# A change to a kernel

A Trainium2 kernel in raw Bass. Each change is traced through the code before it is run; then its result is given, and at the end why.

## The inputs

From the reference program:

~~~python
D_MODEL = 1024
BATCH = 1
SEQ = 256
DEPTH = 2
CTX_LEN = 256
GRID_W = 64
MIX_WIDTH = D_MODEL
A_WIDTH = MIX_WIDTH // 2
A_GROUPS = 4
A_GROUP_CH = A_WIDTH // A_GROUPS
A_CHUNK = 128
NA_HEADS = 8
NA_HEAD_DIM = (MIX_WIDTH - A_WIDTH) // NA_HEADS
NA_WIDTH = NA_HEADS * NA_HEAD_DIM
NA_WIN_ROWS = 8
NA_WIN_COLS = 16
O_NA_Q = 2 * A_WIDTH
O_NA_K = O_NA_Q + NA_WIDTH
O_NA_V = O_NA_K + NA_WIDTH
AB_IN_WIDTH = O_NA_V + NA_WIDTH
FN_WIDTH = MIX_WIDTH // 2
FN_GROUPS = 4
FN_GROUP_CH = FN_WIDTH // FN_GROUPS
GLA_HEADS = 4
GLA_VAL_WIDTH = MIX_WIDTH - FN_WIDTH
GLA_KEY_WIDTH = GLA_VAL_WIDTH // 2
GLA_DK = GLA_KEY_WIDTH // GLA_HEADS
GLA_DV = GLA_VAL_WIDTH // GLA_HEADS
GLA_LOW_RANK = 16
GLA_GATE_TEMP = 16.0
GLA_CHUNK = 64
O_Q = FN_WIDTH
O_K = O_Q + GLA_KEY_WIDTH
O_V = O_K + GLA_KEY_WIDTH
O_G = O_V + GLA_VAL_WIDTH
O_A = O_G + GLA_VAL_WIDTH
CD_IN_WIDTH = O_A + 2 * GLA_LOW_RANK
FFN_HIDDEN = -(-8 * D_MODEL // (3 * 256)) * 256
ROPE_BASE = 10000.0
RMS_EPS = 1e-6
def setup_inputs(seed=0):
    out = dict(first_inputs(seed))
    for name, value in second_inputs(seed + 1).items():
        if name != "x":
            out[name + "_2"] = value
    return out
def setup_inputs(seed=0):
    import zlib
    import numpy as np
    out = dict(_drawn_inputs(seed))
    spreads = {}
    factors = {'ab_sgu_norm_w': 4.17,
     'ab_sgu_b': 4.471,
     'ab_rel_bias': 4.228,
     'cd_decay_b_fwd': 5.575,
     'cd_decay_b_bwd': 6.329,
     'cd_head_norm_w': 4.107,
     'ev_ckv_gain_2': 6.802,
     'ev_sinks_2': 52.553,
     'od_pe_k_2': 37.632,
     'od_pe_v_2': 4.453}
    for name, (base, spread) in spreads.items():
        noise = np.random.default_rng([zlib.crc32(name.encode()), seed]).standard_normal(out[name].shape)
        drawn = base * np.exp(spread * noise) if base else spread * noise
        out[name] = jnp.asarray(drawn.astype(out[name].dtype))
    for name, factor in factors.items():
        out[name] = (out[name] * factor).astype(out[name].dtype)
    return out
~~~

## The kernel

This version passes the check below. Parts that the changes do not touch are left out, as marked.

~~~python
from contextlib import ExitStack
import math
import numpy as np
import concourse.bass as bass
from concourse import mybir
F32 = mybir.dt.float32
U32 = mybir.dt.uint32
F32R = mybir.dt.float32r
ALU = mybir.AluOpType
ACT = mybir.ActivationFunctionType
AX_X = mybir.AxisListType.X
P = 128
D = 1024
DC = D // P
SEQ = 256
CTX = 256
TT = SEQ + CTX
# ... lines 18 to 21 left out
NEG = -1e30
# ... lines 23 to 25 left out
TILES = 16
SLOT = TILES * P
RING = 6
# ... lines 29 to 44 left out
N_SMALL = _at
N_EARLY = COL["final_norm_w"][0]
ARENA = 25440
PASSES = 2
# ... lines 49 to 60 stand in the diff
FFN_AT = [SLOTS_ADA + 10 + 4]
FFN_AT.append(FFN_AT[0] + SLOTS_FFN + 8 + 4 + 4)
FFN_AT.append(FFN_AT[1] + SLOTS_FFN + 8 + 4 + 4 + 4)
HIGH_AHEAD, LOW_AHEAD = 3, 2
N_SLOTS = SLOTS_ADA + 10 + 4 + SLOTS_FFN + 8 + 4 + SLOTS_FFN + 8 + 4 + 8 + SLOTS_FFN + 7 + 4 + 4 + 8 + SLOTS_MOE
class Tally:
    def __init__(self):
        self.count, self.per, self.i = {}, {}, None
    def up(self, name, n=1):
        self.count[name] = self.count.get(name, 0) + n
        v = self.count[name]
        return v + self.i * self.per[name] if self.i is not None and name in self.per else v
    def enter(self, i, per):
        self.i, self.per, self.before = i, per, dict(self.count)
# ... lines 75 to 80 left out
def build(nc, stream, ada_stream, c_rows, small, x_t, ctx_t, mem_t, ab_bias, sgu, t5_bias, band_bias, cmp_bias, out):
    with ExitStack() as ctx:
        def sb(name, cols, dt=F32):
            return ctx.enter_context(nc.sbuf_tensor(name, [P, cols], dt))
        sems = {}
        def sem(name):
            if name not in sems:
                sems[name] = ctx.enter_context(nc.semaphore(name))
            return sems[name]
        with ExitStack() as plain:
            ring, hs, arena = (plain.enter_context(nc.sbuf_tensor(name, [P, cols], F32)) for name, cols in (
# ... lines 92 to 94 left out
        ring_part, hs_part = sb("ring_part", RING * SLOT, F32R), sb("h_part", DC * TT, F32R)
        arena_part = sb("arena_part", ARENA, F32R)
        xs = sb("x_stream", DC * TT)
        consts = sb("consts", N_SMALL)
        mod = sb("mod", 2 * 48 * 2)
        mod_scale = sb("mod_scale", 2 * 2 * DC * 2)
        silu_c = sb("silu_c", 2 * DC)
        rstd = sb("rstd", TT)
# ... lines 103 to 105 left out
        PS = [ctx.enter_context(nc.psum_tensor(f"bank{i}", [P, 512], F32)) for i in range(BANKS)]
        xv = xs[:, :].rearrange("p (c t) -> p c t", c=DC)
        hv = hs[:, :].rearrange("p (c t) -> p c t", c=DC)
        h_part = hs_part[:, :].rearrange("p (c t) -> p c t", c=DC)
        modv = mod[:, :].rearrange("p (l n s) -> p l n s", l=2, n=48)
# ... lines 111 to 116 left out
        def area(at, cols, pattern=None, **dims):
            assert at + cols <= ARENA, (at, cols)
            v = arena[:, at:at + cols]
            return v.rearrange(pattern, **dims) if pattern else v
        def part_area(at, cols, pattern=None, **dims):
            v = arena_part[:, at:at + cols]
            return v.rearrange(pattern, **dims) if pattern else v
        def shift(l, m, c, s):
            return modv[:, l, 24 * m + c, s:s + 1]
        def gain(l, m, c, s):
            return modv[:, l, 24 * m + 16 + c, s:s + 1]
        T5, BAND, CMPB = ARENA - 6656, ARENA - 2560, ARENA - 512
# ... lines 129 to 132 left out
        AT = T5 - 3 * STEP - 2048 - 1024 - 144
        pt_buf = [area(AT + 3 * STEP + 512 * i, 512) for i in range(4)]
        pt_cmp = [[area(AT + 3 * STEP + 2048 + 512 * t + 256 * u, 256) for u in range(2)] for t in range(2)]
        att_stats = area(AT + 3 * STEP + 3072, 144, "p (i k n) -> p i k n", i=3, k=3)
# ... lines 137 to 145 stand in the diff
        qT = area(4096, 2048, "p (c t) -> p c t", c=4)
# ... lines 147 to 156 stand in the diff
        act_high = part_area(6144, 2048, "p (f t) -> p f t", f=FB)
        down_acc = area(8192, 4096, "p (c t) -> p c t", c=DC)
        silu_buf = [area(12288 + 512 * i, 512) for i in range(2)]
        slot_high = [part_area(13312 + SLOT * i, SLOT) for i in range(2)]
        GA = 0
        def ga(cols, pattern=None, **dims):
# ... lines 163 to 252 left out
        def full(b):
            return sem(f"bank_full{b}")
        def free(b):
            return sem(f"bank_free{b}")
# ... lines 257 to 270 left out
            def next_bank(self):
                b = self.round % BANKS
                self.round += 1
                return self.fill(b)
# ... lines 275 to 291 left out
            def emptied(self):
                return self._nth(self.turn - 1)
            def filled(self):
                return self._nth(self.turn - 1) + 1
            def freed(self, turn):
                return free(self._turn(turn)[0]), self._nth(turn) + 1
# ... lines 298 to 347 left out
        def products(book, w, n_out, rhs, cols, kc=DC, ready=None):
# ... lines 349 to 361 left out
                            m.then_inc(sem("slots_used"), 1)
# ... lines 363 to 371 left out
                        m.then_inc(sem("slots_used"), 1)
                m.then_inc(full(b), 1)
        def token_products(book, w, lhs, tiles, n=2, cols=512):
            parts = w.slots(n)
            per = SLOT // cols
            for t in range(tiles):
                b = book.next_bank()
                book.eng.wait_ge(free(b), book.emptied())
                for k in range(DC):
                    s, j = k // per, k % per
                    m = nc.tensor.matmul(PS[b][:, 0:cols], lhs(k, t), parts[s][:, j * cols:(j + 1) * cols],
                                         start=k == 0, stop=k == DC - 1)
                    if j == 0 and ((s == 0 and t == 0) or (s > 0 and t == tiles - 1)):
                        m.then_inc(sem("slots_used"), 1)
                m.then_inc(full(b), 1)
        def sum_pe(book, name, at, cols, chunks=DC):
            b = book.next_bank()
            book.eng.wait_ge(free(b), book.emptied())
            for c in range(chunks):
                if name:
                    book.eng.wait_ge(sem(name), book.up(name))
                m = nc.tensor.matmul(PS[b][:, 0:cols], ones, at(c), start=c == 0, stop=c == chunks - 1)
            m.then_inc(full(b), 1)
        def root_act(book, cols, eps_at, n=D, to=None):
# ... lines 396 to 398 left out
            nc.scalar.activation(to, PS[b][:, 0:cols], ACT.Sqrt, bias=small_at("eps")[:, eps_at:eps_at + 1],
                                 scale=1.0 / n).then_inc(free(b), 1)
        def root_dve(book, cols, to=None):
            to = rstd[:, 0:cols] if to is None else to
            book.turn += 1
# ... lines 404 to 413 stand in the diff
            for c in range(DC):
                for s in range(sides):
                    t = slice(SEQ * s, SEQ * (s + 1))
                    book.eng.wait_ge(sem("scaled"), book.up("scaled"))
                    nc.scalar.activation(hv[:, c, t], hv[:, c, t], ACT.Identity, bias=shift(l, m, c, s))\
                        .then_inc(sem("h_ready"), 1)
        def rms_dve(book, l, m, sides, rooted=False):
            if not rooted:
                root_dve(book, SEQ * sides)
            for c in range(DC):
                for s in range(sides):
                    t = slice(SEQ * s, SEQ * (s + 1))
                    nc.vector.scalar_tensor_tensor(hv[:, c, t], xv[:, c, t], scalev[:, l, m, c, s:s + 1],
                                                   rstd[:, t], ALU.mult, ALU.mult).then_inc(sem("scaled"), 1)
        def residual_dve(book, l, m, sides, between=None):
            for c in range(DC):
                b = book.next_bank()
                book.eng.wait_ge(full(b), book.filled())
                for s in range(sides):
                    t = slice(SEQ * s, SEQ * (s + 1))
                    last = nc.vector.scalar_tensor_tensor(xv[:, c, t], PS[b][:, t], gain(l, m, c, s), xv[:, c, t],
                                                          ALU.mult, ALU.add)
                last.then_inc(free(b), 1)
                if between:
                    between(c)
# ... lines 439 to 447 left out
        def ln_act(book, n):
# ... lines 449 to 453 left out
                nc.scalar.activation(sqv[:, c, X2], xv[:, c, X2], ACT.Square).then_inc(sem("squared"), 1)
            root_act(book, SEQ, 1)
            for c in range(DC):
                book.eng.wait_ge(sem("scaled"), book.up("scaled"))
                nc.scalar.activation(xv[:, c, X2], xv[:, c, X2], ACT.Identity,
                                     bias=small_at("ln_b")[:, n * DC + c:n * DC + c + 1]).then_inc(sem("ln_ready"), 1)
        def ln_residual_dve(book, between=None):
# ... lines 461 to 467 left out
        def round_dve(book, high, value):
            nc.vector.tensor_copy(high, value).then_inc(sem("rounded"), 1)
            book.eng.wait_ge(sem("rounded"), book.up("rounded"))
        def low_dve(low, value, high):
            return nc.vector.tensor_tensor(low, value, high.bitcast(F32), ALU.subtract)
        def split_slot(book, n, i, used=None, per=RING):
            if used is not None:
                book.eng.wait_ge(sem("slots_used"), used if i is None else used + i * per)
            landed = 16 * (n // RING + 1)
            book.eng.wait_ge(sem(f"slot_landed{n % RING}"), landed if i is None else landed + i * (16 * per // RING))
# ... lines 478 to 494 stand in the diff
                    if c < DC:
                        nc.vector.scalar_tensor_tensor(hv[:, c, t], xv[:, c, t], scalev[:, l, m, c, s:s + 1],
                                                       rstd[:, t], ALU.mult, ALU.mult).then_inc(sem("scaled"), 1)
                for s in range(sides):
                    t = slice(SEQ * s, SEQ * (s + 1))
                    if c:
# ... lines 501 to 507 stand in the diff
            b = book.next_bank()
            book.eng.wait_ge(full(b), book.filled())
            nc.scalar.activation(mean[:, :], PS[b][:, X2], ACT.Identity, scale=1.0 / D).then_inc(free(b), 1)
            for c in range(DC):
                book.eng.wait_ge(sem("centred"), book.up("centred"))
                nc.scalar.activation(sqv[:, c, X2], xv[:, c, X2], ACT.Square).then_inc(sem("squared"), 1)
            root_act(book, SEQ, 1)
            biases = [small_at("ln_b")[:, n * DC + c:n * DC + c + 1] for c in range(DC)]
            for c in range(DC):
                book.eng.wait_ge(sem("scaled"), book.up("scaled"))
                nc.scalar.activation(in_high[:, c, X2], xv[:, c, X2], ACT.Identity, bias=biases[c])                    .then_inc(sem("in_high"), 1)
            for c in range(DC):
                book.eng.wait_ge(sem("in_split"), book.up("in_split"))
                nc.scalar.activation(xv[:, c, X2], xv[:, c, X2], ACT.Identity, bias=biases[c])                    .then_inc(sem("ln_ready"), 1)
        def ln_dve(book, n, split=False):
            book.turn += 1
            book.eng.wait_ge(*book.freed(book.turn - 1))
            for c in range(DC):
                nc.vector.tensor_tensor(xv[:, c, X2], xv[:, c, X2], mean[:, :], ALU.subtract)                    .then_inc(sem("centred"), 1)
            book.up("centred", DC)
            root_dve(book, SEQ)
            for c in range(DC + split):
                if c < DC:
                    nc.vector.scalar_tensor_tensor(xv[:, c, X2], xv[:, c, X2],
                                                   small_at("ln_g")[:, n * DC + c:n * DC + c + 1], rstd[:, X2],
                                                   ALU.mult, ALU.mult).then_inc(sem("scaled"), 1)
                if c and split:
                    book.eng.wait_ge(sem("in_high"), book.up("in_high"))
# ... lines 536 to 554 stand in the diff
                for _ in range(2):
                    pair.append(book.next_bank())
                    book.eng.wait_ge(free(pair[-1]), book.emptied())
                for k in range(DC):
                    book.eng.wait_ge(sem("in_split"), book.up("in_split"))
# ... lines 560 to 590 left out
        def ffn_block_dve(book, cols, nf, n, i, ahead, between=None):
# ... lines 592 to 619 left out
        def ffn_pe(book, w, low, cols):
# ... lines 621 to 628 left out
            ffn_block_pe(book, w, low, cols, FFN_REST)
        def ffn_act(book, cols):
            with nc.scalar.Fori(0, FFN_LOOPS) as i:
                book.enter(i, 16, {})
# ... lines 633 to 647 stand in the diff
            with nc.vector.Fori(0, FFN_LOOPS) as i:
                book.enter(i, 16, {"rounded": FB + SLOTS_BLOCK})
                ffn_block_dve(book, cols, FB, FFN_AT[j], i, SLOTS_BLOCK + 2, in_loop)
# ... lines 651 to 668 left out
        def score_at(n, cols, skip=0):
# ... lines 670 to 678 left out
        def attention_pe(book, steps):
            turned, outs = {}, []
# ... lines 681 to 836 left out
        def step(a, units, n, seg, scale, outs, extra=0, gate=None, mask=None, sink=None, joint=False, keep=None,
                 halves=True, copy_dve=False):
# ... lines 839 to 992 left out
        def _(pe):
# ... lines 994 to 998 left out
            def h_ready(sides):
                def ready(k):
                    pe.wait_ge(sem("h_ready"), bk.up("h_ready", sides))
                return ready
# ... lines 1003 to 1005 left out
            def out_products(mixed, sides, outs, kc=DC):
                for taken in outs:
                    pe.wait_ge(*bk.freed(taken))
                products(bk, w, DC, lambda k: mixed(k), SEQ * sides, kc)
# ... lines 1010 to 1018 left out
                        m.then_inc(sem("slots_used"), 1)
# ... lines 1020 to 1023 left out
            for c in range(DC):
                pe.wait_ge(sem("squared"), bk.up("squared"))
# ... lines 1026 to 1032 left out
            for n in range(TILES):
                columns, rows = PS[b][:, 2 * n:2 * n + 2], ada_row[0:2, n * P:(n + 1) * P]
                if n == 0:
                    nc.tensor.matmul(columns, rows, ident[0:2, 0:2], start=True, stop=True)
# ... lines 1037 to 1046 stand in the diff
                b = bk.next_bank()
                pe.wait_ge(free(b), bk.emptied())
                for t in range(4):
                    m = nc.tensor.matmul(PS[b][:, t * P:(t + 1) * P], v_tok[:, t, g * P:(g + 1) * P], sgu_w[:, g, :],
                                         start=True, stop=True)
# ... lines 1052 to 1061 stand in the diff
            marks["cd_normed"] = bk.count["h_ready"]
            products(bk, w, 2, h_x, SEQ)
            products(bk, w, 2, h_all, TT)
            products(bk, w, 4, h_x, SEQ)
# ... lines 1066 to 1068 left out
            low = small_at("w_lowrank", "p (c n) -> p c n", c=DC)
# ... lines 1070 to 1242 left out
                products(bk, w, 4, x_x, SEQ, ready=lambda k: pe.wait_ge(sem("ln_ready"), bk.up("ln_ready")))
# ... lines 1244 to 1253 left out
            products(bk, w, 12, x_x, SEQ, ready=lambda k: pe.wait_ge(sem("ln_ready"), bk.up("ln_ready")))
# ... lines 1255 to 1266 left out
                        m.then_inc(sem("slots_used"), 1)
# ... lines 1268 to 1294 left out
            pe.wait_ge(sem("ln_ready"), bk.up("ln_ready", 8))
# ... lines 1296 to 1357 left out
                            m.then_inc(sem("slots_used"), 1)
# ... lines 1359 to 1388 left out
                                m.then_inc(sem("slots_used"), 1)
# ... lines 1390 to 1423 left out
        def _(act):
            bk = Book(act)
            def to(dst, func=ACT.Copy, rows=slice(0, P), cols=TT, scale=1.0):
                b = bk.next_bank()
                act.wait_ge(full(b), bk.filled())
                nc.scalar.activation(dst, PS[b][rows, 0:cols], func, scale=scale).then_inc(free(b), 1)
            act.wait_ge(sem("small_landed"), 16)
            nc.scalar.activation(silu_c[:, :], small_at("c2"), ACT.Silu).then_inc(sem("silu_c_ready"), 1)
            act.wait_ge(sem("x_landed"), 32)
            squares_act(bk, TT, lambda c: None)
            root_act(bk, TT, 0)
            b = bk.next_bank()
            act.wait_ge(full(b), bk.filled())
            for j in range(4):
# ... lines 1438 to 1461 stand in the diff
                act.wait_ge(sem("act_step"), bk.up("act_step"))
            nc.scalar.activation(stats[:, 20:24], stats[:, 16:20], ACT.Sqrt, bias=small_at("eps")[:, 0:1],
# ... lines 1464 to 1478 stand in the diff
            for g in range(4):
# ... lines 1480 to 1565 left out
            def cross(n):
# ... lines 1567 to 1569 left out
                bk.turn += DC
                if n == 1:
                    ln_act_split(bk, n)
                else:
                    ln_act(bk, n)
            bk.up("in_split", 2 * DC)
            cross(1)
            ffn_act(bk, SEQ)
            ln_act(bk, 2)
            for c in range(8):
# ... lines 1580 to 1598 left out
            def split_high(n, i=None):
# ... lines 1600 to 1602 left out
                where, high = moe_slot(n)
# ... lines 1604 to 1660 left out
        def _(dve):
            bk = Book(dve)
            def to(dst, rows=slice(0, P), cols=TT):
                b = bk.next_bank()
                dve.wait_ge(full(b), bk.filled())
                nc.vector.tensor_copy(dst, PS[b][rows, 0:cols]).then_inc(free(b), 1)
# ... lines 1667 to 1672 left out
                                               nw[:, l, :, 0:sides], ALU.add, ALU.mult).then_inc(sem("mod_ready"), 1)
                dve.wait_ge(sem("mod_ready"), 2 * l + m + 1)
            def with_bias(values, biases):
                nc.vector.tensor_tensor(values, values, biases, ALU.add).then_inc(sem("dve_step"), 1)
                dve.wait_ge(sem("dve_step"), bk.up("dve_step"))
            ada_bv = ada_b.rearrange("p (l n s) -> p l n s", l=2, n=48)
            def ada_chunk(chunk, rows, junk, l, n, sides):
                if sides == 2:
                    if bk.count.get("junk_written"):
                        dve.wait_ge(sem("junk_written"), bk.count["junk_written"])
                    bk.up("junk_written")
                    nc.vector.scalar_tensor_tensor(junk, chunk, 1.0, rows[:, 1, :], ALU.mult, ALU.mult,
                                                   accum_out=modv[:, l, n, 1:2]).then_inc(sem("junk_written"), 1)
                nc.vector.scalar_tensor_tensor(chunk, chunk, 1.0, rows[:, 0, :], ALU.mult, ALU.mult,
                                               accum_out=modv[:, l, n, 0:1]).then_inc(sem("chunk_used"), 1)
            def first_chunks(begin, end):
                for k in range(begin, end):
                    l, n = ADA_FIRST[k]
                    dve.wait_ge(sem(f"chunk_landed{k % FIRST_RING}"), 16 * (k // FIRST_RING + 1))
                    ada_chunk(chunks_first[k % FIRST_RING], rows_first, junk_first, l, n, 2)
            def late_chunk(k):
                l, n = (ADA_OUT + ADA_LOOP + ADA_REST)[k]
                dve.wait_ge(sem(f"late_landed{k % LATE_RING}"), 16 * (k // LATE_RING + 1))
                ada_chunk(chunks_late[k % LATE_RING], rows_late, junk_late, l, n, 2 if n < 16 else 1)
# ... lines 1697 to 1699 left out
            dve.wait_ge(full(b), bk.filled())
            nc.vector.tensor_tensor(mod[:, 0:32], PS[b][:, 0:32], ada_b[:, 0:32], ALU.add).then_inc(free(b), 1)
# ... lines 1702 to 1724 stand in the diff
            for g in range(4):
                b = bk.next_bank()
                dve.wait_ge(full(b), bk.filled())
                in4 = PS[b][:, :].rearrange("p (t q) -> p t q", t=4)
                nc.vector.scalar_tensor_tensor(
                    gate_tmp.rearrange("p (t q) -> p t q", t=4), in4, small_at("sgu_norm_w")[:, g:g + 1],
                    sgu_b[:, g:g + 1, :].broadcast_to([P, 4, P]), ALU.mult, ALU.add).then_inc(free(b), 1)
# ... lines 1732 to 1746 stand in the diff
                    for s in range(sides):
                        t = slice(SEQ * s, SEQ * (s + 1))
                        ins = nc.vector.scalar_tensor_tensor(xv[:, c, t], down_acc[:, c, t], gain(l, 1, c, s),
# ... lines 1750 to 1771 stand in the diff
            bk.turn += 4 + 2 + 2 + 4
            for t in range(4):
                to(v_gla[:, t, :])
            to(lowT[0:32, :], rows=slice(0, 32))
# ... lines 1776 to 1935 left out
            dve.wait_ge(sem("ln_ready"), 2 * DC)
# ... lines 1937 to 2109 left out
            acc_residual(moe_acc)
            ln_dve(bk, 5)
# ... lines 2112 to 2138 stand in the diff
                    .then_inc(sem(f"late_landed{k % LATE_RING}"), 16)
            pool.wait_ge(sem("h_ready"), marks["cd_normed"])
            pool.dma_start(xv[:, :, SEQ:TT], mem_t.rearrange("p (c t) -> p c t", c=DC)).then_inc(sem("mem_landed"), 16)
            for taken in marks["cd_done"]:
                pool.wait_ge(*taken)
            pool.dma_start(area(T5, 4096), t5_bias).then_inc(sem("bias_landed"), 16)
# ... lines 2145 to 2152 left out
        def _(sp):
            def load(n, i=None, per=0, at=None):
                v = n - RING + 2
                if i is not None:
                    v = v + i * per
                if n >= RING:
                    sp.wait_ge(sem("slots_used"), v)
# ... lines 2160 to 2165 stand in the diff
            groups = before // RING
            with nc.sync.Fori(0, groups - 1) as i:
                for n in range(RING, 2 * RING):
                    load(n, i, RING, at=n + i * RING)
# ... lines 2170 to 2174 left out
            sp.wait_ge(sem("passes_known"), 1)
# ... lines 2176 to 2181 left out
            sp.wait_ge(sem("ln_ready"), LN_EVENTS)
# ... lines 2183 to 2193 left out
        f, before = slice(512 * b, 512 * b + 512), slice(512 * b - 512, 512 * b)
# ... lines 2195 to 2280 left out
    for name, (at, w) in COL.items():
# ... lines 2282 to 2285 left out
    c_rows = np.broadcast_to(np.concatenate([i["c"][0], i["c_ctx"]])[None, :], (P, 2 * D))
# ... lines 2287 to 2289 left out
    tiles = [_by_row(i["ada_w"][0][:, 0:2048]), _by_column(w[:, 0:512]), _by_row(w[:, 512:1024]),
             _by_column(w[:, 1024:2048]), _by_row(w[:, 2048:2560])]
# ... lines 2292 to 2322 left out
    flat, at = stream.transpose(0, 2, 1, 3), 0
# ... lines 2324 to 2333 left out
    ab_bias = np.where(ok, rb, np.float32(NEG)).reshape(8, 2, P, SEQ).transpose(2, 0, 1, 3).reshape(P, -1)
    sgu = np.concatenate([i["ab_sgu_w"][0].transpose(2, 0, 1).reshape(P, -1),
                          np.broadcast_to(i["ab_sgu_b"][0].reshape(1, -1), (P, 512))], 1)
# ... lines 2337 to 2348 left out
def kernel(**inputs):
# ... lines 2350 to 2354 left out
    for name, a in zip(_NAMES, arrays):
        given[f"in_{name}"] = a
        args.append(nc.dram_tensor(f"in_{name}", a.shape, F32, kind="ExternalInput").ap())
# ... lines 2358 to 2361 left out
~~~

## The check

Each version is built for the chip and then run in the instruction-level simulator with its race detector on. The run must end, and the outputs must be finite and agree with the reference within bounds. A version can fail by a data race, a semaphore race, a deadlock, NaN or inf, wrong values, a read of memory that it has not written, or a refusal by the build. The simulator fills memory that was never written with NaN and refuses most reads of bytes that still belong to an earlier tile.

## Change 1, to the kernel above

~~~diff
--- before.py
+++ after.py
@@ -49,12 +49,15 @@
 MB = FE // P // FB
 LN_EVENTS = 6 * DC
 SLOTS_ADA = 16 * DC // TILES
-ADA_FIRST = [(0, n) for n in range(16, 48)]
-ADA_OUT = [(1, n) for n in range(12)]
-ADA_LOOP = [(1, n) for n in range(16, 46)]
-ADA_REST = [(1, n) for n in (12, 13, 14, 15, 46, 47)]
+ADA_FIRST = [(0, n) for n in range(16, 40)]
+ADA_OUT = [(1, n) for n in range(7, 15)]
+LOOP_TWO, LOOP_ONE = 3, 6
+ADA_LOOP = [divmod(40 + LOOP_TWO * i + j, 48) if j < LOOP_TWO else (1, 16 + LOOP_ONE * i + j - LOOP_TWO)
+            for i in range(5) for j in range(LOOP_TWO + LOOP_ONE)]
+ADA_REST = [(1, n) for n in (15, 46, 47)]
 ADA_CHUNKS = ADA_FIRST + ADA_OUT + ADA_LOOP + ADA_REST
-FIRST_RING, LATE_RING = 4, 3
+FIRST_RING, LATE_RING = 3, 3
+AB_AT = SLOTS_ADA
 SLOTS_FFN = FC * 3 * DC // TILES
 SLOTS_MOE = EXPERTS * (FE // P) * 3 * DC // TILES
 SLOTS_EXPERT = SLOTS_MOE // EXPERTS
@@ -137,9 +140,9 @@
         sqv = area(0, DC * TT, "p (c t) -> p c t", c=DC)
         ada_row = area(4096, 2048)
         CHUNK = 1024
-        rows_first, rows_late = (area(at, 2048, "p (s k) -> p s k", s=2) for at in (11264, 17920))
-        junk_first, junk_late = area(13312, CHUNK), area(19968, CHUNK)
-        chunks_first = [area(14336 + CHUNK * i, CHUNK) for i in range(FIRST_RING)]
+        rows_first, rows_late = (area(at, 2048, "p (s k) -> p s k", s=2) for at in (20320, 17920))
+        junk_first, junk_late = area(10240, CHUNK), area(19968, CHUNK)
+        chunks_first = [area(22368 + CHUNK * i, CHUNK) for i in range(FIRST_RING)]
         chunks_late = [area(20992 + CHUNK * i, CHUNK) for i in range(LATE_RING)]
         uT = area(0, 2048, "p (g t) -> p g t", g=4)
         v_tok = area(2048, 2048, "p (t c) -> p t c", t=4)
@@ -147,10 +150,16 @@
         kT = area(6144, 2048, "p (c t) -> p c t", c=4)
         v_att = area(8192, 2048, "p (t c) -> p t c", t=4)
         gate_tmp = area(10240, 512)
-        v_junk = area(10752, 512)
-        ab_biasv = area(T5, 4096, "p (h q k) -> p h q k", h=8, q=2)
-        sgu_w = area(T5 + 4096, 512, "p (g q) -> p g q", g=4)
-        sgu_b = area(T5 + 4608, 512, "p (g q) -> p g q", g=4)
+        v_junk = rstd[:, :]
+        AB_BIAS = ARENA - 5120
+        ab_biasv = area(AB_BIAS, 4096, "p (h q k) -> p h q k", h=8, q=2)
+        sgu_w = area(AB_BIAS + 4096, 512, "p (g q) -> p g q", g=4)
+        sgu_b = area(AB_BIAS + 4608, 512, "p (g q) -> p g q", g=4)
+        ab_high = part_area(11264, 4096, "p (c t) -> p c t", c=DC)
+        mixed_high = part_area(4096, 4096, "p (c t) -> p c t", c=DC)
+        ab_slot_high = [part_area(15360 + SLOT * i, SLOT) for i in range(2)]
+        out_slot_high = [part_area(SLOT * i, SLOT) for i in range(2)]
+        sq_out = area(8192, DC * TT, "p (c t) -> p c t", c=DC)
         in_high = part_area(0, 4096, "p (c t) -> p c t", c=DC)
         act_buf = area(17408, 512)
         act_low = part_area(4096, 2048, "p (f t) -> p f t", f=FB)
@@ -404,10 +413,11 @@
             book.eng.wait_ge(*book.freed(book.turn - 1))
             nc.vector.reciprocal(to, to).then_inc(sem("dve_step"), 1)
             book.eng.wait_ge(sem("dve_step"), book.up("dve_step"))
-        def squares_act(book, cols, ready):
+        def squares_act(book, cols, ready, sq=None):
+            sq = sqv if sq is None else sq
             for c in range(DC):
                 ready(c)
-                nc.scalar.activation(sqv[:, c, 0:cols], xv[:, c, 0:cols], ACT.Square).then_inc(sem("squared"), 1)
+                nc.scalar.activation(sq[:, c, 0:cols], xv[:, c, 0:cols], ACT.Square).then_inc(sem("squared"), 1)
         def rms_act(book, l, m, sides, ready):
             squares_act(book, SEQ * sides, ready)
             root_act(book, SEQ * sides, 0)
@@ -478,17 +488,31 @@
             at, high = slice(n % RING * SLOT, (n % RING + 1) * SLOT), slot_high[n % 2]
             round_dve(book, high, ring[:, at])
             low_dve(ring_part[:, at], ring[:, at], high).then_inc(sem("slot_split"), 1)
-        def rms_split_act(book, l, m, sides, ready):
-            squares_act(book, SEQ * sides, ready)
+        def slot_high_act(book, n, highs, fresh=False):
+            if not fresh:
+                book.eng.wait_ge(sem("slots_used"), n)
+            book.eng.wait_ge(sem(f"slot_landed{n % RING}"), 16 * (n // RING + 1))
+            nc.scalar.activation(highs[n % 2], ring[:, n % RING * SLOT:(n % RING + 1) * SLOT], ACT.Copy)\
+                .then_inc(sem("slot_rounded"), 1)
+        def slot_low_dve(book, n, highs):
+            at = slice(n % RING * SLOT, (n % RING + 1) * SLOT)
+            book.eng.wait_ge(sem("slot_rounded"), book.up("slot_rounded"))
+            low_dve(ring_part[:, at], ring[:, at], highs[n % 2]).then_inc(sem("slot_split"), 1)
+        def rms_split_act(book, l, m, sides, ready, sq=None):
+            squares_act(book, SEQ * sides, ready, sq)
             root_act(book, SEQ * sides, 0)
+            shift_high_act(book, l, m, sides, in_high)
+        def shift_high_act(book, l, m, sides, high):
             for c in range(DC):
                 for s in range(sides):
                     t = slice(SEQ * s, SEQ * (s + 1))
                     book.eng.wait_ge(sem("scaled"), book.up("scaled"))
-                    nc.scalar.activation(in_high[:, c, t], hv[:, c, t], ACT.Identity, bias=shift(l, m, c, s))\
+                    nc.scalar.activation(high[:, c, t], hv[:, c, t], ACT.Identity, bias=shift(l, m, c, s))\
                         .then_inc(sem("in_high"), 1)
-        def rms_split_dve(book, l, m, sides):
-            root_dve(book, SEQ * sides)
+        def rms_split_dve(book, l, m, sides, high=None, rooted=False):
+            high = in_high if high is None else high
+            if not rooted:
+                root_dve(book, SEQ * sides)
             for c in range(DC + 1):
                 for s in range(sides):
                     t = slice(SEQ * s, SEQ * (s + 1))
@@ -501,7 +525,7 @@
                         book.eng.wait_ge(sem("in_high"), book.up("in_high"))
                         ins = nc.vector.scalar_tensor_tensor(h_part[:, c - 1, t], hv[:, c - 1, t],
                                                              shift(l, m, c - 1, s),
-                                                             in_high[:, c - 1, t].bitcast(F32), ALU.add, ALU.subtract)
+                                                             high[:, c - 1, t].bitcast(F32), ALU.add, ALU.subtract)
                 if c:
                     ins.then_inc(sem("in_split"), 1)
         def ln_act_split(book, n):
@@ -536,19 +560,64 @@
                     nc.vector.scalar_tensor_tensor(h_part[:, c - 1, X2], xv[:, c - 1, X2],
                                                    small_at("ln_b")[:, n * DC + c - 1:n * DC + c],
                                                    in_high[:, c - 1, X2].bitcast(F32), ALU.add, ALU.subtract)                        .then_inc(sem("in_split"), 1)
-        def split_product(book, w, out_ap, high, low, start, stop, tile=None):
+        def split_product(book, w, out_ap, high, low, start, stop, tile=None, highs=None):
             first = w.t % TILES == 0 if tile is None else tile == 0
             if first:
                 book.eng.wait_ge(sem("slot_split"), book.up("slot_split"))
             n, at = w.t // TILES, (w.t % TILES if tile is None else tile) * P
             w.t += tile is None
-            w_high = slot_high[n % 2][:, at:at + P]
+            w_high = (highs or slot_high)[n % 2][:, at:at + P]
             w_low = ring_part[:, n % RING * SLOT + at:n % RING * SLOT + at + P]
             m = nc.tensor.matmul(out_ap, w_high, high, start=start, stop=False)
             if first:
                 m.then_inc(sem("slots_used"), 1)
             nc.tensor.matmul(out_ap, w_high, low, start=False, stop=False)
             return nc.tensor.matmul(out_ap, w_low, high, start=False, stop=stop)
+        def split_products(book, w, n_out, high, low, cols, highs, ready="in_split"):
+            pair = []
+            for n in range(2):
+                pair.append(book.next_bank())
+                book.eng.wait_ge(free(pair[-1]), book.emptied())
+            for k in range(DC):
+                book.eng.wait_ge(sem(ready), book.up(ready))
+                for n, b in enumerate(pair):
+                    m = split_product(book, w, PS[b][:, 0:cols], high[:, k, 0:cols], low[:, k, 0:cols],
+                                      k == 0, k == DC - 1, tile=n * DC + k, highs=highs)
+                    if k == DC - 1:
+                        m.then_inc(full(b), 1)
+            w.t += TILES
+            more_split_products(book, w, n_out - 2, high, low, cols, highs)
+        def more_split_products(book, w, n_out, high, low, cols, highs):
+            for n in range(n_out):
+                b = book.next_bank()
+                book.eng.wait_ge(free(b), book.emptied())
+                for k in range(DC):
+                    m = split_product(book, w, PS[b][:, 0:cols], high[:, k, 0:cols], low[:, k, 0:cols],
+                                      k == 0, k == DC - 1, highs=highs)
+                m.then_inc(full(b), 1)
+        def split_token_products(book, w, high, low, tiles, highs, n=2):
+            banks = []
+            for t in range(tiles):
+                banks.append(book.next_bank())
+                book.eng.wait_ge(free(banks[-1]), book.emptied())
+            per = DC // n
+            for k in range(DC):
+                r, j = w.t // TILES, k % per
+                if j == 0:
+                    book.eng.wait_ge(sem("slot_split"), book.up("slot_split"))
+                w_high = highs[r % 2][:, j * 512:(j + 1) * 512]
+                w_low = ring_part[:, r % RING * SLOT + j * 512:r % RING * SLOT + (j + 1) * 512]
+                for t, b in enumerate(banks):
+                    x_high, x_low = (x[:, k, t * P:(t + 1) * P] for x in (high, low))
+                    m = nc.tensor.matmul(PS[b][:, :], x_high, w_high, start=k == 0, stop=False)
+                    if j == 0 and t == 0:
+                        m.then_inc(sem("slots_used"), 1)
+                    nc.tensor.matmul(PS[b][:, :], x_high, w_low, start=False, stop=False)
+                    m = nc.tensor.matmul(PS[b][:, :], x_low, w_high, start=False, stop=k == DC - 1)
+                    if k == DC - 1:
+                        m.then_inc(full(b), 1)
+                if j == per - 1:
+                    w.t += TILES
         def ffn_block_pe(book, w, low, cols, nf, first_use=False):
             pair = []
             if first_use:
@@ -633,15 +702,13 @@
                 ffn_block_act(book, cols, FB)
                 book.leave(FFN_LOOPS)
             ffn_block_act(book, cols, FFN_REST)
-        def ffn_begin_dve(book, j, cols, more=None):
+        def ffn_begin_dve(book, j, cols, more=None, clear=True, at=(1, 4)):
             def between(c):
                 if more:
                     more(c)
-                if c == 1:
-                    split_slot(book, FFN_AT[j], None)
-                elif c == 4:
-                    split_slot(book, FFN_AT[j] + 1, None)
-                elif c == 2:
+                if c in at:
+                    split_slot(book, FFN_AT[j] + at.index(c), None)
+                elif c == 2 and clear:
                     nc.vector.memset(down_acc[:, :, 0:cols], 0.0)
             return between
         def ffn_dve(book, j, cols, in_loop=None, in_rest=None):
@@ -1037,10 +1104,10 @@
                 else:
                     m = nc.tensor.transpose(columns, rows, ident[0:2, 0:2])
             m.then_inc(full(b), 1)
-            products(bk, w, 4, h_all, TT, ready=h_ready(2))
-            token_products(bk, w, lambda k, t: hv[:, k, t * P:(t + 1) * P], 4)
-            products(bk, w, 8, h_all, TT)
-            token_products(bk, w, lambda k, t: hv[:, k, t * P:(t + 1) * P], 4)
+            split_products(bk, w, 4, ab_high, h_part, TT, ab_slot_high)
+            split_token_products(bk, w, ab_high, h_part, 4, ab_slot_high)
+            more_split_products(bk, w, 8, ab_high, h_part, TT, ab_slot_high)
+            split_token_products(bk, w, ab_high, h_part, 4, ab_slot_high)
             pe.wait_ge(sem("ab_landed"), 48)
             pe.wait_ge(sem("v_normed"), bk.up("v_normed", 4))
             for g in range(4):
@@ -1052,10 +1119,9 @@
                 m.then_inc(full(b), 1)
             for taken in bk.all_freed(bk.turn - 16, 12):
                 pe.wait_ge(*taken)
-            outs = attention_pe(bk, ab_steps())
-            pe.wait_ge(sem("sgu_ready"), bk.up("sgu_ready", 4))
-            out_products(h_all, 2, outs)
-            sum_pe(bk, "squared", lambda c: sqv[:, c, :], TT)
+            attention_pe(bk, ab_steps())
+            split_products(bk, w, DC, mixed_high, h_part, TT, out_slot_high, ready="mixed_split")
+            sum_pe(bk, "squared", lambda c: sq_out[:, c, :], TT)
             ffn_pe(bk, w, h_part, TT)
             sum_pe(bk, "squared", lambda c: sqv[:, c, :], TT)
             products(bk, w, 4, h_x, SEQ, ready=h_ready(2))
@@ -1438,24 +1504,24 @@
                 m = nc.scalar.activation(ada_row[0:2, j * 512:(j + 1) * 512], PS[b][32 * j:32 * j + 2, :], ACT.Copy)
             m.then_inc(free(b), 1)
             bk.turn += 1
-            act.wait_ge(sem("mod_ready"), 1)
             def silu_rows(rows, times):
                 act.wait_ge(sem("c_rows_landed"), 16 * times)
                 nc.scalar.activation(rows, rows, ACT.Silu).then_inc(sem("c_rows_ready"), 1)
-            def rms_shift(l, m, sides):
-                for c in range(DC):
-                    for s in range(sides):
-                        t = slice(SEQ * s, SEQ * (s + 1))
-                        act.wait_ge(sem("scaled"), bk.up("scaled"))
-                        nc.scalar.activation(hv[:, c, t], hv[:, c, t], ACT.Identity, bias=shift(l, m, c, s))\
-                            .then_inc(sem("h_ready"), 1)
-            rms_shift(0, 0, 2)
+            slot_high_act(bk, AB_AT, ab_slot_high, fresh=True)
+            act.wait_ge(sem("mod_ready"), 1)
+            shift_high_act(bk, 0, 0, 2, ab_high)
+            slot_high_act(bk, AB_AT + 1, ab_slot_high, fresh=True)
             silu_rows(rows_first, 1)
             for g in range(4):
                 to(uT[:, g, :], ACT.Gelu_apprx_tanh)
+                if g == 1:
+                    slot_high_act(bk, AB_AT + 2, ab_slot_high)
+            slot_high_act(bk, AB_AT + 3, ab_slot_high)
+            slot_high_act(bk, AB_AT + 4, ab_slot_high)
             for t in range(4):
                 to(v_tok[:, t, :], ACT.Gelu_apprx_tanh)
             act.wait_ge(*bk.freed(bk.turn - 1))
+            slot_high_act(bk, AB_AT + 5, ab_slot_high)
             for t in range(4):
                 nc.scalar.activation(v_junk, v_tok[:, t, :], ACT.Square, accum_out=stats[:, 16 + t:17 + t])\
                     .then_inc(sem("act_step"), 1)
@@ -1464,15 +1530,27 @@
                                  scale=1.0 / 512).then_inc(sem("v_root"), 1)
             for c in range(4):
                 to(qT[:, c, :])
+                if c == 1:
+                    slot_high_act(bk, AB_AT + 6, ab_slot_high)
+            for n in range(7, 10):
+                slot_high_act(bk, AB_AT + n, ab_slot_high)
             bk.turn += 4 + 4 + 4
             act.wait_ge(sem("ab_landed"), 48)
+            act.wait_ge(sem("sgu_ready"), 4)
+            slot_high_act(bk, AB_AT + 10, out_slot_high, fresh=True)
+            slot_high_act(bk, AB_AT + 11, out_slot_high, fresh=True)
             attention_act(bk, ab_steps())
+            act.wait_ge(*bk.freed(bk.turn - 1))
+            for c in range(DC):
+                nc.scalar.activation(mixed_high[:, c, :], hv[:, c, :], ACT.Copy).then_inc(sem("mixed_high"), 1)
+            slot_high_act(bk, AB_AT + 12, out_slot_high)
             silu_rows(rows_late, 2)
+            slot_high_act(bk, AB_AT + 13, out_slot_high)
             bk.turn += DC
             last = lambda c: act.wait_ge(*bk.freed(bk.turn - DC + c))
             added = lambda c: act.wait_ge(sem("ffn_added"), bk.up("ffn_added"))
             act.wait_ge(sem("mod_ready"), 2)
-            rms_split_act(bk, 0, 1, 2, last)
+            rms_split_act(bk, 0, 1, 2, last, sq_out)
             ffn_act(bk, TT)
             act.wait_ge(sem("mod_ready"), 4)
             rms_act(bk, 1, 0, 2, added)
@@ -1702,23 +1780,34 @@
             dve.wait_ge(*bk.freed(bk.turn - 1))
             mod_scaled(0, 0)
             dve.wait_ge(sem("x_landed"), 32)
-            rms_dve(bk, 0, 0, 2, rooted=True)
+            slot_low_dve(bk, AB_AT, ab_slot_high)
+            rms_split_dve(bk, 0, 0, 2, ab_high, rooted=True)
+            slot_low_dve(bk, AB_AT + 1, ab_slot_high)
             bk.turn += 4 + 4
             dve.wait_ge(sem("c_rows_ready"), 1)
-            first_chunks(0, 20)
+            for n in range(2, 7):
+                first_chunks(3 * n - 6, 3 * n - 3)
+                slot_low_dve(bk, AB_AT + n, ab_slot_high)
             dve.wait_ge(sem("v_root"), bk.up("v_root"))
             nc.vector.reciprocal(stats[:, 20:24], stats[:, 20:24]).then_inc(sem("dve_step"), 1)
             dve.wait_ge(sem("dve_step"), bk.up("dve_step"))
             for t in range(4):
                 nc.vector.tensor_scalar(v_tok[:, t, :], v_tok[:, t, :], stats[:, 20 + t:21 + t], None, ALU.mult)\
                     .then_inc(sem("v_normed"), 1)
-            first_chunks(20, 32)
+            first_chunks(15, 18)
+            slot_low_dve(bk, AB_AT + 7, ab_slot_high)
+            first_chunks(18, 21)
+            bk.turn += 4
+            for c in range(2):
+                to(kT[:, c, :])
+            slot_low_dve(bk, AB_AT + 8, ab_slot_high)
+            first_chunks(21, 24)
             dve.wait_ge(sem("chunk_used"), len(ADA_FIRST))
-            with_bias(modv[:, 0, 16:48, :], ada_bv[:, 0, 16:48, :])
+            with_bias(modv[:, 0, 16:40, :], ada_bv[:, 0, 16:40, :])
             mod_scaled(0, 1)
-            bk.turn += 4
-            for c in range(4):
+            for c in range(2, 4):
                 to(kT[:, c, :])
+            slot_low_dve(bk, AB_AT + 9, ab_slot_high)
             for t in range(4):
                 to(v_att[:, t, :])
             dve.wait_ge(sem("ab_landed"), 48)
@@ -1732,15 +1821,21 @@
                 dve.wait_ge(*bk.freed(bk.turn - 1))
                 nc.vector.tensor_tensor(hv[:, g, :], gate_tmp, uT[:, g, :], ALU.mult).then_inc(sem("sgu_ready"), 1)
                 dve.wait_ge(sem("sgu_ready"), bk.up("sgu_ready"))
+            slot_low_dve(bk, AB_AT + 10, out_slot_high)
+            slot_low_dve(bk, AB_AT + 11, out_slot_high)
             attention_dve(bk, ab_steps())
+            for c in range(DC):
+                dve.wait_ge(sem("mixed_high"), bk.up("mixed_high"))
+                low_dve(h_part[:, c, :], hv[:, c, :], mixed_high[:, c, :]).then_inc(sem("mixed_split"), 1)
             nc.vector.memset(junk_late[:, 0:1], 0.0).then_inc(sem("late_room"), 1)
             def out_chunks(c):
                 if c == 0:
                     dve.wait_ge(sem("c_rows_ready"), 2)
-                if c < 6:
-                    late_chunk(2 * c)
-                    late_chunk(2 * c + 1)
-            residual_dve(bk, 0, 0, 2, between=ffn_begin_dve(bk, 0, TT, out_chunks))
+                elif c in (1, 3):
+                    slot_low_dve(bk, AB_AT + 12 + c // 2, out_slot_high)
+                for k in ((0, 1), (2,), (3, 4), (), (5,), (6,), (7,), ())[c]:
+                    late_chunk(k)
+            residual_dve(bk, 0, 0, 2, between=ffn_begin_dve(bk, 0, TT, out_chunks, clear=False, at=(4, 5)))
             rms_split_dve(bk, 0, 1, 2)
             def ffn_residual(l, sides):
                 for c in range(DC):
@@ -1750,22 +1845,35 @@
                                                              xv[:, c, t], ALU.mult, ALU.add)
                     ins.then_inc(sem("ffn_added"), 1)
                 dve.wait_ge(sem("ffn_added"), bk.up("ffn_added", DC))
+            mod_flat = mod[:, :].rearrange("p (n s) -> p n s", s=2)
             def loop_chunks(f, i):
-                for j in ((0, 1), (2,), (3, 4), (5,))[f]:
+                for j in ((0, 1), (2, 3, 4), (5, 6), (7, 8))[f]:
                     k = len(ADA_OUT) + j
-                    dve.wait_ge(sem(f"late_landed{k % LATE_RING}"), i * 32 + 16 * (k // LATE_RING + 1))
-                    nc.vector.scalar_tensor_tensor(
-                        chunks_late[k % LATE_RING], chunks_late[k % LATE_RING], 1.0, rows_late[:, 0, :], ALU.mult, ALU.mult,
-                        accum_out=modv[:, 1, bass.ds(i * 6 + ADA_LOOP[j][1], 1), 0]).then_inc(sem("chunk_used"), 1)
+                    chunk = chunks_late[k % LATE_RING]
+                    dve.wait_ge(sem(f"late_landed{k % LATE_RING}"), i * 48 + 16 * (k // LATE_RING + 1))
+                    if j < LOOP_TWO:
+                        at = bass.ds(i * LOOP_TWO + 40 + j, 1)
+                        dve.wait_ge(sem("junk_written"), i * LOOP_TWO + bk.count["junk_written"] + j)
+                        nc.vector.scalar_tensor_tensor(junk_late, chunk, 1.0, rows_late[:, 1, :], ALU.mult, ALU.mult,
+                                                       accum_out=mod_flat[:, at, 1]).then_inc(sem("junk_written"), 1)
+                    else:
+                        at = bass.ds(i * LOOP_ONE + 48 + 16 + j - LOOP_TWO, 1)
+                    nc.vector.scalar_tensor_tensor(chunk, chunk, 1.0, rows_late[:, 0, :], ALU.mult, ALU.mult,
+                                                   accum_out=mod_flat[:, at, 0]).then_inc(sem("chunk_used"), 1)
             def rest_chunks(f, i):
-                for k in ((42, 43, 44), (45, 46, 47))[f]:
-                    late_chunk(k)
-                if f == 1:
+                if f == 0:
+                    bk.up("junk_written", 5 * LOOP_TWO)
+                    late_chunk(len(ADA_OUT + ADA_LOOP))
+                else:
+                    late_chunk(len(ADA_OUT + ADA_LOOP) + 1)
+                    late_chunk(len(ADA_OUT + ADA_LOOP) + 2)
                     dve.wait_ge(sem("chunk_used"), len(ADA_CHUNKS))
+                    with_bias(modv[:, 0, 40:48, :], ada_bv[:, 0, 40:48, :])
                     with_bias(modv[:, 1, 0:16, :], ada_bv[:, 1, 0:16, :])
                     with_bias(modv[:, 1, 16:48, 0], ada_bv[:, 1, 16:48, 0])
                     mod_scaled(1, 0)
                     mod_scaled(1, 1, 1)
+            dve.wait_ge(sem("cleared"), 1)
             ffn_dve(bk, 0, TT, loop_chunks, rest_chunks)
             ffn_residual(0, 2)
             rms_dve(bk, 1, 0, 2)
@@ -2112,27 +2220,24 @@
         @block.gpsimd
         def _(pool):
             pool.dma_start(consts[:, 0:N_EARLY], small[:, 0:N_EARLY]).then_inc(sem("small_landed"), 16)
-            pool.dma_start(xv[:, :, 0:SEQ], x_t.rearrange("p (c t) -> p c t", c=DC)).then_inc(sem("x_landed"), 16)
-            pool.dma_start(xv[:, :, SEQ:TT], ctx_t.rearrange("p (c t) -> p c t", c=DC)).then_inc(sem("x_landed"), 16)
             pool.wait_ge(sem("slots_used"), 6)
-            pool.dma_start(area(11264, 2048), c_rows).then_inc(sem("c_rows_landed"), 16)
-            def first_chunk(k):
+            pool.dma_start(area(20320, 2048), c_rows).then_inc(sem("c_rows_landed"), 16)
+            for k in range(len(ADA_FIRST)):
                 if k >= FIRST_RING:
                     pool.wait_ge(sem("chunk_used"), k - FIRST_RING + 1)
                 pool.dma_start(chunks_first[k % FIRST_RING], ada_stream[k, :, :])\
                     .then_inc(sem(f"chunk_landed{k % FIRST_RING}"), 16)
-            for k in range(16):
-                first_chunk(k)
-            pool.dma_start(area(T5 + 4096, 1024), sgu).then_inc(sem("ab_landed"), 16)
-            pool.dma_start(area(T5, 4096), ab_bias).then_inc(sem("ab_landed"), 16)
-            for k in range(16, 24):
-                first_chunk(k)
-            pool.dma_start(consts[:, N_EARLY:], small[:, N_EARLY:]).then_inc(sem("ab_landed"), 16)
-            for k in range(24, len(ADA_FIRST)):
-                first_chunk(k)
+                if k == 12:
+                    pool.dma_start(consts[:, N_EARLY:], small[:, N_EARLY:]).then_inc(sem("ab_landed"), 16)
+            pool.wait_ge(sem("chunk_used"), len(ADA_FIRST))
+            pool.dma_start(area(AB_BIAS + 4096, 1024), sgu).then_inc(sem("ab_landed"), 16)
+            pool.dma_start(area(AB_BIAS, 4096), ab_bias).then_inc(sem("ab_landed"), 16)
             pool.wait_ge(sem("late_room"), 1)
             pool.dma_start(area(17920, 2048), c_rows).then_inc(sem("c_rows_landed"), 16)
             for k in range(len(ADA_CHUNKS) - len(ADA_FIRST)):
+                if k == len(ADA_OUT):
+                    pool.wait_ge(sem("in_split"), 2 * DC)
+                    nc.gpsimd.memset(down_acc[:, :, :], 0.0).then_inc(sem("cleared"), 1)
                 if k >= LATE_RING:
                     pool.wait_ge(sem("chunk_used"), len(ADA_FIRST) + k - LATE_RING + 1)
                 pool.dma_start(chunks_late[k % LATE_RING], ada_stream[len(ADA_FIRST) + k, :, :])\
@@ -2160,6 +2265,8 @@
                 at = n if at is None else at
                 sp.dma_start(ring[:, n % RING * SLOT:(n % RING + 1) * SLOT], stream[at, :, :])\
                     .then_inc(sem(f"slot_landed{n % RING}"), 16)
+            sp.dma_start(xv[:, :, 0:SEQ], x_t.rearrange("p (c t) -> p c t", c=DC)).then_inc(sem("x_landed"), 16)
+            sp.dma_start(xv[:, :, SEQ:TT], ctx_t.rearrange("p (c t) -> p c t", c=DC)).then_inc(sem("x_landed"), 16)
             for n in range(RING):
                 load(n)
             before = N_SLOTS - SLOTS_MOE
~~~

### Trace

1. The diff, hunk by hunk:
   - Ada chunk lists are re-cut to 24 + 8 + 45 + 3; `AB_AT` = 8 is new.
   - Arena areas move: `rows_first`, `junk_first`, `chunks_first`, `v_junk` (now `rstd`) and `AB_BIAS`. New areas are `ab_high`, `mixed_high`, `ab_slot_high`, `out_slot_high` and `sq_out`.
   - Helpers: `slot_high_act`, `slot_low_dve`, `shift_high_act`, `split_products`, `split_token_products`. `rms_split_*` and `squares_act` take buffers.
   - `ffn_begin_dve` loses its clear and moves its splits to c = 4, 5.
   - PE: the AB products and out product become split ones; the `sgu_ready` and `outs` waits go.
   - ACT and DVE: slot highs and lows are interleaved; the norm is split with `in_split`; `mixed_high` and `mixed_split` are added; chunk loops change.
   - Pool: memset of `down_acc` with `cleared`. SP: the x loads.

2. Chunk coverage. `ADA_FIRST` gives (0,16..39) and `ADA_OUT` gives (1,7..14). The loop gives 40 + 3i + j, that is 40..54, so (0,40..47) and (1,0..6), plus (1,16..45). The rest gives (1,15), (1,46), (1,47). The total is 80, as before. `mod_scaled(0, 1)` needs columns 32..39 and the shift needs 24..31; both are in the first 24. The gain at 40..47 is first needed in `ffn_residual`, after `rest_chunks` adds its bias.

3. Loop waits. For j=0, k=8 and the wait is 48 + 48i on ring 2. Nine chunks per trip over three rings make 48 per ring per trip. `junk_written` before the loop is 24 + 8 = 32; trip 0 waits 32, 33, 34 and trip 4 ends at 46, with 47 made in total. The rest then does `bk.up("junk_written", 5 * LOOP_TWO)` and waits 47. These agree.

4. Do the moved areas collide? `chunks_first` ends at 22368 + 3072 = 25440 = `ARENA`. The bias at 20320..25440 overlaps the rows and chunks, but the pool first waits `chunk_used` 24. `junk_first` (10240..11264) meets `gate_tmp`; DVE waits `chunk_used` 24, made by later in-order DVE instructions. `v_junk` is `rstd`: ACT has waited all 16 `scaled`, so the norm's reads are over. `ab_slot_high` ends at 19456, below 20320.

5. Slot pipeline, is there a cycle? Slots run 8..17 for AB and 18..21 for out. `slot_high_act` waits `slots_used >= n`, meaning slot n-1 has begun and n-2 has ended, so `highs[n % 2]` is free. By hand: slot 10 is rounded after u columns 0 and 1; its wait of 10 needs slot 9 begun, whose low DVE makes right after the norm. Slot 14 is rounded after q1; its wait of 14 needs slot 13 begun, whose low is in the range(2, 7) loop. DVE's low 14 waits ACT, which has already given `v_root` and needs nothing further from DVE. Slot 17 waits for slot 16 begun; DVE has made low 16 after kT 0 and 1. No cycle appears.

6. The out product. ACT waits `sgu_ready` 4 before writing 0..4096 over `uT` and `v_tok`, so their readers are done. Slot 20 needs `slots_used` 20, hence slot 19 begun, already split before attention. DVE at c=0 waits `c_rows_ready` 2, which follows. Low 20 at c=1 and low 21 at c=3 precede their products at c=4 and c=6. Whether `freed(bk.turn - 1)` covers every attention output lies in lines left out.

7. `down_acc` (8192..12288) overlaps `sq_out`. Pool waits `in_split` 16. The AB norm now makes 8 and the FFN norm 8 more; the sixteenth follows the root that consumed the squares. DVE waits `cleared` before the FFN. GpSimd writes only SBUF here, so the Trainium skill's PSUM page does not restrict it.

8. Step 7 shows the `in_split` total has risen. Who else counts it absolutely? PE counts through `book.up`, and it takes the new 8 in `split_products` with `ready="in_split"`. ACT has an unchanged line `bk.up("in_split", 2 * DC)` just before `cross(1)`, and `cross(1)` calls `ln_act_split`. The 16 stood for the increments made before that layer norm: two split FFN norms of 8. The count matched the passing code. Does the new ACT code raise its own `in_split` elsewhere? `shift_high_act` only raises `scaled`; `slot_high_act` raises nothing of this name; the mixed copies only increment `mixed_high`. ACT's tally therefore stays 16, while DVE's AB norm adds 8 real increments, making 24 before the cross norm.

9. Consequence in `ln_act_split`. After the `in_high` pass, ACT does `book.eng.wait_ge(sem("in_split"), book.up("in_split"))` for c = 0..7, that is 17 to 24, and then overwrites `xv[:, c, X2]` in place with the bias added. The wait should stand for DVE's instruction in `ln_dve` that reads `xv[:, c - 1, X2]` and writes `h_part`, whose increments are now 25..32. All eight waits can pass on older increments.

10. Does something else order that read before the write? DVE's read of chunk c waits for ACT's `in_high` c, which gives the opposite direction. The `scaled` waits order DVE's earlier write only. ACT goes from its eighth `in_high` straight to the writes, while DVE may still be at the last chunks. Nothing ties ACT's write to DVE's read, and the overview page of the Trainium skill states that engines run independently and meet only through semaphores. If the write wins, the low part holds the bias twice.

11. Other places. The fixed pool waits on `slots_used`, `chunk_used` and `late_room` are still consistent. x on the SP queue keeps the full 32 wait. `rms_split_act` writes `in_high` over `out_slot_high` only after the last out banks are freed.

12. Weighing: the chunk, slot and area changes close. The stale offset of 16 against 24 leaves ACT's in-place write of `xv` unordered with DVE's read on every schedule. A race detector should report that pair as a data race; wrong values would come only later. The forecast is a data race in the first cross-attention's layer norm.

Verdict before the run: it fails with a data race (chance of passing: 7 in 100).

### Result

The version failed with a data race.

~~~text
RaceCondition: Single-core race (core 0)
WRITE(x_stream) without proper synchronization with prior op READ(x_stream) which is DVE instruction #1059, but this WRITE is only synchronized with DVE instructions through #1058.
Prior Instruction I-10452 : DVE TensorScalarPtr wait:S[in_high]>=47 out=[dt.float32r@h_part_set+3072:[[4096, 128], [1, 256]]] in=[dt.float32@x_stream_set+3072:[[4096, 128], [1, 256]], dt.float32@consts_set+604:[[6134, 128], [1, 1]], dt.float32@arena_part_set+3072:[[25440, 128], [1, 256]]] op0=AluOpType.add reverse0=False op1=AluOpType.subtract reverse1=False apply_transpose=False is_tensor_scalar_addr=False is_scalar_tensor_tensor=True is_tensor_tensor_scan=False negate_second_output=False  update:S[in_split]++1
Current Instruction I-8085 : ACT Activation wait:S[in_split]>=23 out=[dt.float32@x_stream_set+3072:[[4096, 128], [1, 256]]] in=[dt.float32@x_stream_set+3072:[[4096, 128], [1, 256]], dt.float32@consts_set+604:[[6134, 128], [1, 1]], 1, 0] func=ActivationFunctionType.Identity  update:S[ln_ready]++1
~~~

## Trying a fix

Steps 8 to 10 found this fault. ACT's `in_split>=23` is 16 + 7, for chunk 6 at `x_stream` offset 3072; DVE instruction #1059 makes increment 31. The seed `bk.up("in_split", 2 * DC)` must become 24; the pool's absolute 16 remains right.

~~~diff
--- before.py
+++ after.py
@@ -1651,5 +1651,5 @@
                 else:
                     ln_act(bk, n)
-            bk.up("in_split", 2 * DC)
+            bk.up("in_split", 3 * DC)
             cross(1)
             ffn_act(bk, SEQ)
~~~

With 24 as the seed, ACT waits for 25 to 32, so each in-place write of `xv` follows the DVE read of that chunk. DVE's reads need only `in_high`, which ACT has already raised eight times, so no cycle arises. The remaining risk is a second fault later in the run, hidden by this stop; the other printed counts agree, so a pass is likely. Chance of passing: 90 in 100.

The patched version passed the check.

The patched version passed, which confirms the seed of 24 and that no second fault hid behind this stop in the simulator; it was not run on a chip. The one edited line cures the fault. It gives up no part of the change and only the overlap that was the race itself, and the printed lines show no other place to mend.

## Why change 1 failed

The deciding rule is in the Trainium skill's architecture overview: engines run in parallel and meet only through semaphores, so a wait orders only the increments that its count covers and the work ordered before them. Before the change, 16 earlier increments matched `2 * DC`, and each wait named the right read. A chip is exposed too: if ACT wrote first, DVE would add the bias to a value that already has it, and the low part would be too large by one bias (not run).

The trace in hindsight. The forecast was right. Step 8 decided it, by setting ACT's 16 against the real 24; step 9's ranges 17 to 24 and 25 to 32 recount correctly.

In step 8, "`shift_high_act` only raises `scaled`" holds for ACT's tally, through `book.up("scaled")`. Of the semaphores themselves it would be false: that helper waits on `scaled` and increments `in_high`. The conclusion stands either way, since neither is `in_split`.

Step 1 is too wide in "`ffn_begin_dve` loses its clear and moves its splits to c = 4, 5": the defaults `clear=True, at=(1, 4)` keep both, and only the printed call for the first FFN changes them.

Step 10 is false in "The `scaled` waits order DVE's earlier write only": DVE issues the reads of chunks 0 to 5 before the eighth `scaled` write, and the message counts ACT as synchronized through #1058. Only chunks 6 and 7 lack an order, which its "may still be at the last chunks" nearly says, so "Nothing ties ACT's write to DVE's read" holds for those two alone. Its "the low part holds the bias twice" is false as well: `in_high`, which holds the bias once, is subtracted, so the low part would hold one bias too many, and high and low together would hold it twice.

Step 8's second split FFN norm rested on left-out lines. The message's `in_high` ≥ 47 fits 16 + 16 + 8 earlier increments plus 7, and the pass with `3 * DC` supports it. Step 6 left the attention outputs' `freed` wait open; the patched version's pass settles that for the simulator.

To carry over. When a change adds increments to a semaphore that an engine counts with a fixed number, in `up(name, n)` or in an absolute wait, recount that number for every engine that waits on it later. Then see which accesses other waits still order.
